# Depthwise-convolution taps moved from the Vector engine to Scalar products and GpSimd adds, with the attention and convolution scratch laid out afresh

A Trainium2 kernel in raw Bass, reviewed for correctness before it was run.

## The reference

~~~python
import jax, jax.numpy as jnp
from jax import lax
import numpy as np
D_MODEL = 2048
BATCH = 1
SEQ = 256
DEPTH = 1
N_HEADS = 16
HEAD_DIM = 128
ATTN_WIDTH = N_HEADS * HEAD_DIM
MOBA_BLOCK = 256
MOBA_TOPK = 3
Q_CHUNK = 64
CONV_WIDTH = 1024
CONV_KERNEL = 31
D_FF = 5632
LN_EPS = 1e-5
DN_ALPHA = (2 * DEPTH) ** 0.25
DN_BETA = (8 * DEPTH) ** -0.25
IN_SPLITS = [ATTN_WIDTH, ATTN_WIDTH, ATTN_WIDTH, 2 * CONV_WIDTH, D_MODEL, D_MODEL]
IN_COLS = sum(IN_SPLITS)
kernel_name = "moba_conformer_gated_hybrid_deepnorm"
def alibi_slopes():
    return jnp.asarray(np.array([2.0 ** (-8.0 * (h + 1) / N_HEADS) for h in range(N_HEADS)], dtype=np.float32))
def layer_norm(x, g, b):
    xf = x.astype(jnp.float32)
    mu = jnp.mean(xf, -1, keepdims=True)
    var = jnp.mean(jnp.square(xf - mu), -1, keepdims=True)
    return ((xf - mu) * lax.rsqrt(var + LN_EPS)).astype(x.dtype) * g + b
def swiglu(x, wg, wu, wd):
    return (jax.nn.silu(x @ wg) * (x @ wu)) @ wd
def moba_attention(q, k, v):
    B, H, S, Dh = q.shape
    L = MOBA_BLOCK
    nb = -(-S // L)
    pad = ((0, 0), (0, 0), (0, nb * L - S), (0, 0))
    kp = jnp.pad(k, pad)
    vp = jnp.pad(v, pad)
    k_blk = kp.reshape(B, H, nb, L, Dh)
    v_blk = vp.reshape(B, H, nb, L, Dh)
    k_mean = jnp.mean(k_blk.astype(jnp.float32), axis=3)
    q_blk = jnp.arange(S) // L
    gate = jnp.einsum('bhsd,bhnd->bhsn', q.astype(jnp.float32), k_mean)
    past = jnp.arange(nb)[None, :] < q_blk[:, None]
    gate = jnp.where(past, gate, -jnp.inf)
    n_sel = min(MOBA_TOPK, nb)
    _, sel_idx = lax.top_k(gate, n_sel)
    sel_valid = jnp.arange(n_sel)[None, :] < q_blk[:, None]
    scale = HEAD_DIM ** -0.5
    slopes = alibi_slopes()
    sl4 = slopes.reshape(1, H, 1, 1)
    sl5 = slopes.reshape(1, H, 1, 1, 1)
    bi = jnp.arange(B)[:, None, None, None]
    hi = jnp.arange(H)[None, :, None, None]
    def chunk(c):
        t0 = c * Q_CHUNK
        t = t0 + jnp.arange(Q_CHUNK)
        q_c = lax.dynamic_slice_in_dim(q, t0, Q_CHUNK, axis=2)
        idx_c = lax.dynamic_slice_in_dim(sel_idx, t0, Q_CHUNK, axis=2)
        val_c = lax.dynamic_slice_in_dim(sel_valid, t0, Q_CHUNK, axis=0)
        k_sel = k_blk[bi, hi, idx_c]
        v_sel = v_blk[bi, hi, idx_c]
        s_sel = idx_c[..., None] * L + jnp.arange(L)
        sc_sel = jnp.einsum('bhqd,bhqnld->bhqnl', q_c, k_sel).astype(jnp.float32) * scale
        sc_sel = sc_sel - sl5 * (t[:, None, None] - s_sel).astype(jnp.float32)
        sc_sel = jnp.where(val_c[:, :, None], sc_sel, -jnp.inf)
        own0 = (t0 // L) * L
        k_own = lax.dynamic_slice_in_dim(kp, own0, L, axis=2)
        v_own = lax.dynamic_slice_in_dim(vp, own0, L, axis=2)
        s_own = own0 + jnp.arange(L)
        sc_own = jnp.einsum('bhqd,bhld->bhql', q_c, k_own).astype(jnp.float32) * scale
        sc_own = sc_own - sl4 * (t[:, None] - s_own[None, :]).astype(jnp.float32)
        sc_own = jnp.where(s_own[None, :] <= t[:, None], sc_own, -jnp.inf)
        scores = jnp.concatenate([sc_sel.reshape(B, H, Q_CHUNK, n_sel * L), sc_own], axis=-1)
        p = jax.nn.softmax(scores, axis=-1)
        p_sel = p[..., :n_sel * L].reshape(B, H, Q_CHUNK, n_sel, L).astype(v.dtype)
        p_own = p[..., n_sel * L:].astype(v.dtype)
        return (jnp.einsum('bhqnl,bhqnld->bhqd', p_sel, v_sel)
                + jnp.einsum('bhql,bhld->bhqd', p_own, v_own))
    outs = lax.map(chunk, jnp.arange(S // Q_CHUNK))
    return outs.transpose(1, 2, 0, 3, 4).reshape(B, H, S, Dh)
def conformer_conv(u, w_dw, b_dw, ln_g, ln_b, w_pw2):
    a, g = jnp.split(u, 2, axis=-1)
    h = a * jax.nn.sigmoid(g)
    h = lax.conv_general_dilated(h, w_dw, window_strides=(1,), padding=[(CONV_KERNEL - 1, 0)],
                                 dimension_numbers=('NWC', 'WIO', 'NWC'),
                                 feature_group_count=CONV_WIDTH) + b_dw
    h = jax.nn.silu(layer_norm(h, ln_g, ln_b))
    return h @ w_pw2
def token_mixer(h, w_in, conv_dw, conv_db, conv_ln_g, conv_ln_b, w_conv_out, w_attn_out, w_out):
    B, S, _ = h.shape
    z = h @ w_in
    q, k, v, u, ga, gc = jnp.split(z, list(np.cumsum(IN_SPLITS)[:-1]), axis=-1)
    to_heads = lambda t: t.reshape(B, S, N_HEADS, HEAD_DIM).transpose(0, 2, 1, 3)
    o = moba_attention(to_heads(q), to_heads(k), to_heads(v))
    y_attn = o.transpose(0, 2, 1, 3).reshape(B, S, ATTN_WIDTH) @ w_attn_out
    y_conv = conformer_conv(u, conv_dw, conv_db, conv_ln_g, conv_ln_b, w_conv_out)
    merged = jax.nn.sigmoid(ga) * y_attn + jax.nn.sigmoid(gc) * y_conv
    return merged @ w_out
def setup_inputs(seed: int = 0) -> dict:
    key = jax.random.key(seed)
    ks = jax.random.split(key, 24)
    f32 = jnp.float32
    nrm = lambda k, shape, s: jax.random.normal(k, shape, f32) * s
    gain = lambda k, n: 1.0 + nrm(k, (DEPTH, n), 0.02)
    bias = lambda k, n: nrm(k, (DEPTH, n), 0.02)
    return {
        "x": jax.random.normal(ks[0], (BATCH, SEQ, D_MODEL), f32),
        "ln1_g": gain(ks[1], D_MODEL), "ln1_b": bias(ks[2], D_MODEL),
        "ffn1_wg": nrm(ks[3], (DEPTH, D_MODEL, D_FF), D_MODEL ** -0.5),
        "ffn1_wu": nrm(ks[4], (DEPTH, D_MODEL, D_FF), D_MODEL ** -0.5),
        "ffn1_wd": nrm(ks[5], (DEPTH, D_FF, D_MODEL), DN_BETA * D_FF ** -0.5),
        "w_in": nrm(ks[6], (DEPTH, D_MODEL, IN_COLS), D_MODEL ** -0.5),
        "conv_dw": nrm(ks[7], (DEPTH, CONV_KERNEL, 1, CONV_WIDTH), CONV_KERNEL ** -0.5),
        "conv_db": bias(ks[8], CONV_WIDTH),
        "conv_ln_g": gain(ks[9], CONV_WIDTH), "conv_ln_b": bias(ks[10], CONV_WIDTH),
        "w_conv_out": nrm(ks[11], (DEPTH, CONV_WIDTH, D_MODEL), DN_BETA * CONV_WIDTH ** -0.5),
        "w_attn_out": nrm(ks[12], (DEPTH, ATTN_WIDTH, D_MODEL), DN_BETA * ATTN_WIDTH ** -0.5),
        "w_out": nrm(ks[13], (DEPTH, D_MODEL, D_MODEL), DN_BETA * D_MODEL ** -0.5),
        "ln2_g": gain(ks[14], D_MODEL), "ln2_b": bias(ks[15], D_MODEL),
        "ffn2_wg": nrm(ks[16], (DEPTH, D_MODEL, D_FF), D_MODEL ** -0.5),
        "ffn2_wu": nrm(ks[17], (DEPTH, D_MODEL, D_FF), D_MODEL ** -0.5),
        "ffn2_wd": nrm(ks[18], (DEPTH, D_FF, D_MODEL), DN_BETA * D_FF ** -0.5),
        "ln3_g": gain(ks[19], D_MODEL), "ln3_b": bias(ks[20], D_MODEL),
    }
def reference(x, ln1_g, ln1_b, ffn1_wg, ffn1_wu, ffn1_wd, w_in, conv_dw, conv_db, conv_ln_g, conv_ln_b,
              w_conv_out, w_attn_out, w_out, ln2_g, ln2_b, ffn2_wg, ffn2_wu, ffn2_wd, ln3_g, ln3_b):
    h = x
    for l in range(DEPTH):
        h = layer_norm(DN_ALPHA * h + 0.5 * swiglu(h, ffn1_wg[l], ffn1_wu[l], ffn1_wd[l]), ln1_g[l], ln1_b[l])
        mix = token_mixer(h, w_in[l], conv_dw[l], conv_db[l], conv_ln_g[l], conv_ln_b[l],
                          w_conv_out[l], w_attn_out[l], w_out[l])
        h = layer_norm(DN_ALPHA * h + mix, ln2_g[l], ln2_b[l])
        h = layer_norm(DN_ALPHA * h + 0.5 * swiglu(h, ffn2_wg[l], ffn2_wu[l], ffn2_wd[l]), ln3_g[l], ln3_b[l])
    return h
_drawn_inputs = setup_inputs
def setup_inputs(seed=0):
    import zlib
    import numpy as np
    out = dict(_drawn_inputs(seed))
    spreads = {}
    factors = {'ln1_g': 2.681,
     'ln1_b': 2.69,
     'conv_db': 8.0,
     'conv_ln_g': 160.699,
     'conv_ln_b': 168.867,
     'ln2_g': 2.757,
     'ln2_b': 2.718,
     'ln3_g': 24.644,
     'ln3_b': 24.365}
    for name, (base, spread) in spreads.items():
        noise = np.random.default_rng([zlib.crc32(name.encode()), seed]).standard_normal(out[name].shape)
        drawn = base * np.exp(spread * noise) if base else spread * noise
        out[name] = __import__('jax').numpy.asarray(drawn.astype(out[name].dtype))
    for name, factor in factors.items():
        out[name] = (out[name] * factor).astype(out[name].dtype)
    return out
~~~

## The kernel before

This version passed the check below.

Parts that the change does not touch are left out, as marked.

~~~python
from contextlib import ExitStack
import numpy as np
import concourse.bass as bass
from concourse import mybir
F32 = mybir.dt.float32
F32R = mybir.dt.float32r
ACT = mybir.ActivationFunctionType
ALU = mybir.AluOpType
AX_X = mybir.AxisListType.X
P = 128
D = 2048
T = 256
TT = T // P
FF = 5632
H = 16
DH = 128
CC = 1024
TAPS = 31
PAD = TAPS - 1
EPS = 1e-5
ALPHA = 2.0 ** 0.25
SCALE = DH ** -0.5
COLS = 512
UK = 2
UNIT = UK * COLS
RAW = 4
SPLIT = 8
SPLIT0 = 2
GROUP = 4
KD = D // P
UD = KD // UK
KF = FF // P
UF = KF // UK
KC = CC // P
UC = KC // UK
NFF = FF // COLS
ND = D // COLS
BLK = COLS // P
HG = 4
NG = H // HG
NORM_ORDER = ((0, 0), (0, 1), (1, 0), (1, 1), (0, 2), (0, 3), (1, 2), (1, 3))
SC = 3 * P
STEP = 32
QD = P // STEP
GK = 4
GW = GK * COLS
SLOTS = 6
RING = 4
PIECES = KD // GK
PLAIN = 8
A11, A21, A12, A22, S1, S2, S3, S4 = range(8)
BX, BY, BZ, BW = range(4)
FULL = ("P1a", "P1b", "D1", "D2", "P5a", "P5b", "P6a", "P3a", "P6b", "P3b", "P7a", "P7b", "D3", "P4a", "P2a", "P2b",
        "D4", "P4b")
FIRST = ("P1", "P5", "P2", "u1", "P6", "u3", "P7", "P3", "g1", "D3", "P4", "g3", "D4")
HALF_SOURCE = {"P1": "qa", "P5": "qa", "P6": "qa", "P4": "qa", "P7": "ra", "P3": "ua", "P2": "ga", "u1": "rb", "u3": "ub",
               "g1": "qb", "g3": "gb"}
FULL_LOADS = {"qa": "P4a", "qb": "P4b", "ra": "P7a", "D1": "D1", "ua": "P3a", "D2": "D2", "rb": "P7b", "ub": "P3b",
              "D3": "D3", "gb": "P2b", "ga": "P2a", "D4": "D4"}
FIRST_LOADS = {"qa": "P4", "ra": "P7", "ua": "P3", "ga": "u3", "rb": "u1", "ub": "u3", "qb": "g1", "D3": "D3", "gb": "g3",
               "D4": "D4"}
WEIGHTS = {"qa": ("g", 0), "qb": ("g", 1), "ga": ("g", 2), "gb": ("g", 3), "ra": ("u", 0), "rb": ("u", 1), "ua": ("u", 2),
           "ub": ("u", 3)}
FULL_SUMS = ("T1a", "T3a", "T2a", "T2b", "T4b")
HALF_SUMS = ("T1", "T3", "T2", "T4")
TAIL = ((9, 0), (9, 1), (10, 0), (10, 1), (10, 2), (10, 3))
TAIL_SEEDS = ((0, 0), (0, 1), (1, 0), (1, 1), (2, 0), (3, 0), (2, 1), (3, 1))
# ... lines 68 to 75 left out
class Groups:
# ... lines 77 to 116 left out
    def slots(self):
        where, wait, count, seen = [], [], [], [0] * SLOTS
        for f in range(2):
            free = {x: n - SLOTS for n, x in enumerate((4, 5, 0, 1, 2, 3) if f else (0, 1, 4, 5, 2, 3))}
            for k in range(self.begin[f][1], self.begin[f + 1][1]):
# ... lines 122 to 126 left out
                free[x] = self.freed[k]
        return where, wait, count
class Segment:
    def __init__(self, before, n, chunks, iters):
# ... lines 131 to 170 left out
def build(nc, stream, groups, xT, x, ln, conv_ln, conv_w, conv_b, consts, out):
    conv_in, first_q, heads, gates, attn_out, conv_out, mix_out = segments()
    G = Groups()
    slot_of, slot_wait, slot_count = G.slots()
    N1 = G.begin[1][0]
    bounce = nc.dram_tensor("bounce", (TT, QD, STEP, QD, BLK, STEP), F32, kind="Internal").ap()
    ctx = ExitStack()
    with ctx:
# ... lines 179 to 240 left out
        sig = mix("sig", [P, 2 * ND, TT, COLS])
        oT_hi = mix("oT_hi", [P, H, T], F32R)
        oT_lo = mix("oT_lo", [P, H, T], F32R)
        qT = mix("qT", [P, HG, T])
        kT = mix("kT", [P, HG, T])
        vt = mix("vt", [P, TT, COLS])
        ch = mix("ch", [P, KC, PAD + T])
        alibi = mix("alibi", [P, SC + H])
        cw = mix("cw", [P, KC * TAPS + KC])
        assert at[0] <= hid_end
        gc_at = hid_at + 4 * ND * TT * COLS
        pr = place("pr", [P, HG, SC], at=gc_at)
        pT = place("pT", [P, HG, SC], at=gc_at + 4 * HG * SC)
        cacc = place("cacc", [P, 2, T], at=gc_at + 8 * HG * SC)
        ln_gb[1] = place("ln2_gb", [P, 2, D], at=x_at + 4 * S1 * 2 * GK * P)
        cT_hi = place("cT_hi", [P, KC, T], F32R, at=x_at)
        cT_lo = place("cT_lo", [P, KC, T], F32R, at=x_at + 4 * KC * T)
        ct = place("ct", [P, TT, CC], at=x_at + 8 * KC * T)
        cgb = place("cgb", [P, 2, CC], at=x_at + 8 * KC * T + 4 * TT * CC)
        acc = ctx.enter_context(nc.psum_tensor("acc", [P, 4, COLS], F32))
        tb = ctx.enter_context(nc.psum_tensor("tb", [P, 4, COLS], F32))
        def sem(name):
            return ctx.enter_context(nc.semaphore(name))
        raw_loaded = [sem(f"raw_loaded{s}") for s in range(RAW)]
        hi_ready = sem("hi_ready")
        lo_ready = sem("lo_ready")
# ... lines 267 to 304 left out
        res_loaded = sem("res_loaded")
        ident_loaded = sem("ident_loaded")
        gb_loaded = sem("gb_loaded")
        cgb_loaded = sem("cgb_loaded")
        alibi_loaded = sem("alibi_loaded")
        cw_loaded = sem("cw_loaded")
        half_ready = sem("half_ready")
        ln_step = sem("ln_step")
        var_ready = sem("var_ready")
        rstd_ready = sem("rstd_ready")
        ln_ready = sem("ln_ready")
        ch_ready = sem("ch_ready")
        conv_step = sem("conv_step")
        qk_ready = sem("qk_ready")
        s_ready = sem("s_ready")
        smax_ready = sem("smax_ready")
        exp_ready = sem("exp_ready")
        p_ready = sem("p_ready")
        pT_ready = sem("pT_ready")
        silu_ready = sem("silu_ready")
        gated = sem("gated")
        merged = sem("merged")
        stored = sem("stored")
        u0_conv = 0
        u0_q = u0_conv + 2
        u0_heads = u0_q + 1
        u1_heads = 2
        u0_gates = u0_heads + 2 * NG
        u1_attn = u1_heads + 2 * NG
        u0_convo = u0_gates + ND - 1
        u0_mix = u0_convo + ND
# ... lines 336 to 344 left out
        TH = 2 + 2 + HG + HG + 2
# ... lines 346 to 349 left out
        HALVES = 2
# ... lines 351 to 392 left out
        def _(sp):
            def load(seg, i, j):
# ... lines 395 to 398 left out
                sp.dma_start(raw[:, seg.raw(j)], src).then_inc(raw_loaded[seg.raw(j)], 16)
            def loads(seg, first=0):
                with sp.Fori(first, seg.iters) as i:
                    for j in range(seg.n):
# ... lines 403 to 414 left out
            def load_half(k, half):
                two = slice(2 * half, 2 * half + 2)
                sp.dma_start(g_raw[slot_of[k]][:, two].rearrange("p k n -> p (k n)"),
                             groups[k, :, half * 2 * COLS:(half + 1) * 2 * COLS]).then_inc(half_loaded[2 * k + half], 16)
            def load_ffn(f, first, last):
                for k in range(first, last):
                    load_group(k)
# ... lines 422 to 448 left out
            load_once(first_q)
            sp.dma_start(alibi[:], consts[:, P:P + SC + H]).then_inc(alibi_loaded, 16)
            sp.dma_start(cw[:, 0:KC * TAPS], conv_w).then_inc(cw_loaded, 16)
            sp.dma_start(cw[:, KC * TAPS:], conv_b).then_inc(cw_loaded, 16)
            loads(heads)
            loads(gates)
# ... lines 455 to 482 left out
        def _(act):
            def hi(seg, i, *units):
                for j in units:
                    v = seg.before(i, j, SPLIT)
# ... lines 487 to 490 left out
                    act.wait_ge(raw_loaded[seg.raw(j)], seg.loaded(i, j))
                    act.activation(w_hi[:, seg.split(j)], raw[:, seg.raw(j)], ACT.Copy).then_inc(hi_ready, 1)
            def tile_full(seg, i, c, last, t):
                if t == 0:
# ... lines 495 to 497 left out
            def block_hi(dst, bank, filled):
                act.wait_ge(tr_full, filled)
                act.activation(dst, tb[:, bank].rearrange("p (b n) -> p b n", b=BLK), ACT.Copy).then_inc(lhs_hi, 1)
            def after_norm(t0, ahead, dst_hi, keep=None):
                def piece_hi(n):
                    t, p = NORM_ORDER[n]
                    block_hi(dst_hi(p, t), 2 * t + p % 2, t0 + n + 1)
                def keep_raw(n):
                    t, p = NORM_ORDER[n]
                    if keep:
                        act.wait_ge(lhs_lo, b_ln2 + n + 1)
                        act.activation(keep(p, t), tb[:, 2 * t + p % 2].rearrange("p (b n) -> p b n", b=BLK),
                                       ACT.Copy).then_inc(s_raw, 1)
                ahead(0)
                piece_hi(0)
# ... lines 513 to 527 left out
            def g_split(n, source):
                if n >= RING:
                    act.wait_ge(g_used, n - RING + 1)
                if N1 <= n < N1 + RING:
                    act.wait_ge(unit_used, max(u for u in range(mix_out.unit(ND - 1, UD)) if (u + SPLIT0) % SPLIT // 2 == n % RING) + 1)
                act.activation(g_hi[:, n % RING], source[:], ACT.Copy).then_inc(g_hi_ready, 1)
            def loaded(k):
                act.wait_ge(g_loaded[slot_of[k]], 16 * loads_before(k))
# ... lines 536 to 541 left out
            def hidden_hi(f, b):
                for t in range(TT):
                    act.wait_ge(hid_in[t], 16 * QD * (trips(f, b) + 1))
                    act.activation(by_step(hT_hi, b, t), h_in[:, t], ACT.Copy).then_inc(h_hi, 1)
            def factors_hi(f):
                for n, s_n in enumerate((S1, S3, S2, S4)):
                    act.wait_ge(s_made, 4 * f + n + 1)
                    act.activation(xF_hi[:, s_n], raw_F[:, s_n], ACT.Copy).then_inc(x_hi, 1)
            def plain_block_rest(f):
                for g in range(4 + f, 8):
# ... lines 552 to 564 left out
            def seed(f, b, name):
# ... lines 566 to 573 left out
                else:
                    act.wait_ge(emptied, TT * (G.row_no[f, b, "D1" if name == "D4" and b < NFF - 1 else "D2"] + 1))
                if j == 0 and f == 0:
                    act.wait_ge(res_loaded, 16)
                if j == 0 and f == 1:
                    act.wait_ge(ln_ready, 18)
                for t, bank in enumerate(row_banks(b, name)):
                    act.activation(bank, res[:, t, c * COLS:(c + 1) * COLS], ACT.Copy,
                                   scale=1.0 if j else ALPHA).then_inc(seeded, 1)
            def empty(f, b, name):
                j, c = rows_of(b)[name]
                act.wait_ge(g_used, G.at[f, b, name] + 1)
                for t, bank in enumerate(row_banks(b, name)):
                    act.activation(res[:, t, c * COLS:(c + 1) * COLS], bank, ACT.Copy).then_inc(emptied, 1)
            def fork(f, b, dst, src, behind):
                act.wait_ge(g_used, G.at[f, b, behind] + 1)
                act.activation(dst, src, ACT.Copy).then_inc(forked, 1)
            def save(f, b, t, behind):
                act.wait_ge(hid_out[t], 16 * trips(f, b))
                fork(f, b, c_sb[:, t], bank_sets[b % 2][:, BX], behind)
            def first_block(f):
                b = 1
                X, Y, Z, W = (tb[:, bank] for bank in (BX, BY, BZ, BW))
# ... lines 597 to 618 left out
            def full_block(f, b):
                X, Y, Z, W = (bank_sets[b % 2][:, bank] for bank in (BX, BY, BZ, BW))
# ... lines 621 to 661 left out
            def hidden_hi_last(f):
                for t in range(TT):
                    act.wait_ge(h_turned, TT * f + t + 1)
                    act.activation(last_hidden(hT_hi, t), last_turn(t), ACT.Copy).then_inc(h_hi, 1)
            def seed_last(f, first, last):
                for c, t in TAIL_SEEDS[first:last]:
                    act.activation(tail_bank(c, t), res[:, t, c * COLS:(c + 1) * COLS], ACT.Copy).then_inc(tail_seeded, 1)
            def tail(f):
                b = NFF - 1
# ... lines 671 to 690 left out
                if f == 0:
                    act.wait_ge(var_ready, 1)
                    for c in (2, 3):
                        act.activation(res[:, 0, c * COLS:(c + 1) * COLS], tail_bank(c, 0), ACT.Copy).then_inc(tail_out, 1)
            def ffn(f):
                plain_block_rest(f)
# ... lines 697 to 702 left out
            for q, blocks in enumerate((slice(0, 2), slice(2, 4), slice(4, 8))):
                act.wait_ge(x_loaded[q], 16)
                act.activation(xF_hi[:, A11:A21 + 1, blocks], x_stage[:, blocks].rearrange("p k (t n) -> p t k n", t=TT),
                               ACT.Copy).then_inc(x_hi, 1)
                for h in ((0,), (1,), (2, 3))[q]:
                    two = slice(2 * (h % 2), 2 * (h % 2) + 2)
                    act.wait_ge(half_loaded[h], 16)
                    act.activation(g_hi[:, h // 2, two], g_raw[slot_of[h // 2]][:, two], ACT.Copy).then_inc(half_hi, 1)
            for p in (2, 3):
                act.wait_ge(x_loaded[p + 1], 16)
                for t in range(TT):
                    act.activation(piece(p, t)[0], x_stage[:, GK * p:GK * (p + 1), t * P:(t + 1) * P],
                                   ACT.Copy).then_inc(x_hi, 1)
                loaded(p)
                g_split(p, g_raw[slot_of[p]])
            ffn(0)
            def conv_block(n):
                for t in range(TT):
                    act.wait_ge(tr_full, t_conv + 2 * n + t + 1)
                    act.activation(ch[:, BLK * n:BLK * (n + 1), PAD + t * P:PAD + (t + 1) * P],
                                   tb[:, t].rearrange("p (b n) -> p b n", b=BLK), ACT.Copy).then_inc(ch_ready, 1)
            def conv_gate(c, last):
                for t in range(TT):
                    tile_full(conv_in, 0, c, last, t)
                    act.activation(act_sb[:, t], acc[:, t], ACT.Sigmoid).then_inc(acc_out[0], 1)
            def conv_ahead(n):
                hi(conv_in, 0, *((0, 1, 2, 3), (4,), (5,), (6,), (7,))[n])
            after_norm(t_ln1, conv_ahead, lambda p, t: xT_hi[:, BLK * p:BLK * (p + 1), t * P:(t + 1) * P])
            hi(conv_in, 0, 8, 9, 10, 11)
            conv_gate(0, UD - 1)
            hi(conv_in, 0, *range(12, 24))
            conv_block(0)
            hi(conv_in, 0, 24, 25, 26, 27)
            conv_gate(2, 3 * UD - 1)
            hi(conv_in, 0, 28, 29, 30, 31)
            hi(first_q, 0, *range(8))
            conv_block(1)
            with act.Fori(0, NG) as g:
                tg = TH * g + t_heads
                hi(heads, g, 0, 1, 2, 3)
                for t in range(TT):
                    if t == 0:
                        act.wait_ge(tile0_full, heads.chunk(g, 0))
                        act.wait_ge(tr_full, tg - TH + 4)
                    else:
                        act.wait_ge(unit_used, heads.unit(g, 0))
                    act.activation(act_sb[:, t], acc[:, t], ACT.Copy).then_inc(acc_out[0], 1)
                hi(heads, g, 4, 5, 6, 7)
                for t in range(TT):
                    act.wait_ge(tr_full, tg + (t + 1))
                    act.activation(qT[:, :, t * P:(t + 1) * P], tb[:, t].rearrange("p (b n) -> p b n", b=HG),
                                   ACT.Copy).then_inc(qk_ready, 1)
                hi(heads, g, 8, 9, 10, 11)
                for t in range(TT):
                    tile_full(heads, g, 0, UD - 1, t)
                    act.activation(act_sb[:, t], acc[:, 2 + t], ACT.Copy).then_inc(acc_out[1], 1)
                hi(heads, g, 12, 13, 14, 15)
                for t in range(TT):
                    act.wait_ge(tr_full, tg + (2 + t + 1))
                    act.activation(kT[:, :, t * P:(t + 1) * P], tb[:, 2 + t].rearrange("p (b n) -> p b n", b=HG),
                                   ACT.Copy).then_inc(qk_ready, 1)
                hi(heads, g, 16, 17, 18, 19)
                for t in range(TT):
                    tile_full(heads, g, 1, 2 * UD - 1, t)
                    act.activation(vt[:, t], acc[:, t], ACT.Copy).then_inc(acc_out[0], 1)
                hi(heads, g, 20, 21, 22, 23)
                act.wait_ge(smax_ready, 3 * g + 3)
                for h in range(HG):
                    for q, cols in enumerate((slice(0, P), slice(P, SC))):
                        n = HG * q + h
                        act.activation(pr[:, h, cols], pr[:, h, cols], ACT.Exp, bias=nmax[:, n:n + 1], scale=SCALE,
                                       accum_out=ssum[:, n:n + 1]).then_inc(exp_ready, 1)
                hi(heads, g, 24, 25, 26, 27)
                for t in range(TT):
                    tile_full(heads, g, 2, 3 * UD - 1, t)
                    act.activation(sig[:, bass.ds(g, 1), t], acc[:, 2 + t:3 + t], ACT.Sigmoid).then_inc(acc_out[1], 1)
                hi(heads, g, 28, 29, 30, 31)
                for h in range(HG):
                    act.wait_ge(tr_full, tg + (8 + h + 1))
                    act.activation(pT[:, h], tb[:, h, 0:SC], ACT.Copy).then_inc(pT_ready, 1)
                for b in range(2):
                    act.wait_ge(tr_full, tg + (12 + b + 1))
                    act.activation(oT_hi[:, bass.ds(4 * g + 2 * b, 2)],
                                   tb[:, b].rearrange("p (h n) -> p h n", h=2), ACT.Copy).then_inc(lhs_hi, 1)
            def conv_out_gate(i):
                for t in range(TT):
                    if t == 0:
                        act.wait_ge(tile0_full, gates.chunk(i - 1, 0))
                    else:
                        act.wait_ge(unit_used, gates.unit(i - 1, 0))
                    act.activation(sig[:, bass.ds(i + (ND - 1), 1), t], acc[:, t:t + 1],
                                   ACT.Sigmoid).then_inc(acc_out[0], 1)
            with act.Fori(1, ND) as i:
                hi(gates, i - 1, 0, 1, 2, 3)
                conv_out_gate(i)
                hi(gates, i - 1, 4, 5, 6, 7)
# ... lines 799 to 835 left out
        def _(dve):
            steps = [0]
            pieces_done = [0]
            def lo(seg, i, *units):
                for j in units:
                    dve.wait_ge(hi_ready, seg.unit(i, j) + 1)
# ... lines 842 to 849 left out
            def block_lo(dst, hi_part, bank, done):
                dve.wait_ge(lhs_hi, done)
                dve.tensor_tensor(dst, tb[:, bank].rearrange("p (b n) -> p b n", b=BLK), f32(hi_part),
                                  ALU.subtract).then_inc(lhs_lo, 1)
            def step(ins):
                ins.then_inc(ln_step, 1)
                steps[0] += 1
                return steps[0]
# ... lines 858 to 861 left out
            def loaded(k):
                dve.wait_ge(g_loaded[slot_of[k]], 16 * (slot_count[k] - sum(slot_of[h] == slot_of[k] for h in range(HALVES))))
            def add(out, a, b):
                dve.tensor_tensor(out[:], a[:], b[:], ALU.add).then_inc(t_ready, 1)
            def lo_group(f, b, name, load):
                g_lo_of(G.at[f, b, name], source(f, b, load))
# ... lines 868 to 871 left out
            def gate_rows(f, b):
                for t in range(TT):
                    dve.wait_ge(gated_ffn, TT * ups(f, b) + t + 1)
                    if b == 0:
                        up_in = acc[:, BW if t else BZ]
                        dve.wait_ge(g_used, G.first[f, 0] + PLAIN)
                        dve.scalar_tensor_tensor(out=act_sb[:, t], in0=act_sb[:, t], scalar=0.5, in1=up_in,
                                                 op0=ALU.mult, op1=ALU.mult).then_inc(multiplied, 1)
                    else:
                        dve.wait_ge(upped, TT * ((NFF - 1) * f + b))
                        dve.scalar_tensor_tensor(out=act_sb[:, t], in0=act_sb[:, t], scalar=0.5, in1=c_sb[:, t],
                                                 op0=ALU.mult, op1=ALU.mult).then_inc(multiplied, 1)
                for t in range(TT):
                    dve.wait_ge(multiplied, TT * ups(f, b) + TT)
# ... lines 886 to 975 left out
            def gate_last(f, t):
# ... lines 977 to 979 left out
                dve.scalar_tensor_tensor(out=act_sb[:, t], in0=act_sb[:, t], scalar=0.5, in1=c_sb[:, t],
                                         op0=ALU.mult, op1=ALU.mult).then_inc(multiplied, 1)
            def hidden_lo_last(f):
                for t in range(TT):
# ... lines 984 to 1038 left out
            def add_rows(t, cols, seg, i, uses):
                tile_full(seg, i, 0, seg.n - 1, t)
                dve.scalar_tensor_tensor(out=res[:, t, cols], in0=res[:, t, cols], scalar=ALPHA, in1=acc[:, t],
                                         op0=ALU.mult, op1=ALU.add).then_inc(acc_out[0], 1)
            def row_stats(t, c, cols, use):
                dve.wait_ge(acc_out[0], 2 * use + t + 1)
                return dve.bn_stats(stats[:, t, c], res[:, t, cols])
            def finish_stats(t, last, groups):
                dve.wait_ge(ln_step, step(last))
                done = step(dve.bn_aggr(mv[:, t], stats[:, t, 0:groups].rearrange("p a b -> p (a b)")))
                dve.wait_ge(ln_step, done)
                dve.tensor_scalar(var_eps[:, t], mv[:, t, 1:2], EPS, None, ALU.add).then_inc(var_ready, 1)
            def norm_pieces(t, pieces, gb, source=None):
                marks = []
# ... lines 1053 to 1061 left out
                for p, mark in zip(pieces, marks):
                    cols = slice(p * COLS, (p + 1) * COLS)
                    dve.wait_ge(ln_step, mark)
                    dve.scalar_tensor_tensor(out=res[:, t, cols], in0=act_sb[:, p % 2], scalar=rstd[:, t],
                                             in1=gb[:, 1, cols], op0=ALU.mult, op1=ALU.add).then_inc(ln_ready, 1)
            last_cols = slice((ND - 1) * COLS, D)
            def norm(n, b0, ahead, last_rows, dst):
# ... lines 1069 to 1164 left out
                piece_lo(6)
                piece_lo(7)
                rs[0] += 2
            def to_xT(p, t):
                blocks, cols = slice(BLK * p, BLK * (p + 1)), slice(t * P, (t + 1) * P)
                return xT_hi[:, blocks, cols], xT_lo[:, blocks, cols]
            norm_first(ln_gb[0])
            def conv_value(c, last, use):
                for t in range(TT):
                    dve.wait_ge(acc_out[0], 2 * use + t + 1)
                    tile_full(conv_in, 0, c, last, t)
                    dve.tensor_tensor(act_sb[:, t], act_sb[:, t], acc[:, 2 + t], ALU.mult).then_inc(acc_out[1], 1)
            dve.memset(ch[:, :, 0:PAD], 0.0).then_inc(conv_step, 2)
            lo(conv_in, 0, *range(8, 20))
            conv_value(1, 2 * UD - 1, u0_conv)
            lo(conv_in, 0, *range(20, 32))
            lo(first_q, 0, 0, 1, 2, 3)
            conv_value(3, 4 * UD - 1, u0_conv + 1)
            lo(first_q, 0, 4, 5, 6, 7)
            dve.wait_ge(ch_ready, 4)
            dve.wait_ge(cw_loaded, 32)
            dve.wait_ge(alibi_loaded, 16)
            NT = 2 * TAPS
            with dve.Fori(0, NG) as g:
                tg = TH * g + t_heads
                def taps(first, count):
                    for n in range(first, min(first + count, NT)):
                        k, j = n % 2, n // 2
                        rows = ch[:, bass.ds(2 * g + k, 1), j:j + T].rearrange("p a n -> p (a n)")
                        w = cw[:, bass.ds(2 * TAPS * g + (k * TAPS + j), 1)]
                        dve.wait_ge(conv_step, NT * g + (n + 1))
                        if j == 0:
                            ins = dve.tensor_scalar(cacc[:, k], rows, w, cw[:, bass.ds(2 * g + (KC * TAPS + k), 1)],
                                                    ALU.mult, ALU.add)
                        else:
                            ins = dve.scalar_tensor_tensor(out=rows if j == TAPS - 1 else cacc[:, k], in0=rows,
                                                           scalar=w, in1=cacc[:, k], op0=ALU.mult, op1=ALU.add)
                        ins.then_inc(conv_step, 1)
                for j in range(20):
                    lo(heads, g, j)
                    taps(2 * j, 2)
                for h in range(HG):
                    dve.wait_ge(tr_full, tg + (4 + h + 1))
                    dve.scalar_tensor_tensor(out=pr[:, h], in0=alibi[:, 0:SC],
                                             scalar=alibi[:, bass.ds(HG * g + (SC + h), 1)],
                                             in1=tb[:, h, 0:SC], op0=ALU.mult, op1=ALU.add).then_inc(s_ready, 1)
                dve.wait_ge(s_ready, HG * g + HG)
                dve.tensor_reduce(smax[:, 0:HG], pr[:, :, 0:P], AX_X, ALU.max).then_inc(smax_ready, 1)
                dve.tensor_reduce(smax[:, HG:2 * HG], pr[:, :, P:SC], AX_X, ALU.max).then_inc(smax_ready, 1)
                dve.wait_ge(smax_ready, 3 * g + 2)
                dve.tensor_scalar(nmax[:], smax[:], -SCALE, None, ALU.mult).then_inc(smax_ready, 1)
                for j in range(20, 24):
                    lo(heads, g, j)
                    taps(2 * j, 2)
                lo(heads, g, 24)
                dve.wait_ge(exp_ready, 2 * HG * g + 2 * HG)
                dve.reciprocal(rsum[:], ssum[:]).then_inc(p_ready, 1)
                dve.wait_ge(p_ready, (2 * HG + 1) * g + 1)
                for h in range(HG):
                    for q, cols in enumerate((slice(0, P), slice(P, SC))):
                        n = HG * q + h
                        dve.tensor_scalar(pr[:, h, cols], pr[:, h, cols], rsum[:, n:n + 1], None,
                                          ALU.mult).then_inc(p_ready, 1)
                taps(48, 2)
                for j in range(25, 32):
                    lo(heads, g, j)
                    taps(2 * j, 2)
                for b in range(2):
                    two = bass.ds(4 * g + 2 * b, 2)
                    dve.wait_ge(lhs_hi, 2 * g + (b_heads + b + 1))
                    dve.tensor_tensor(oT_lo[:, two], tb[:, b].rearrange("p (h n) -> p h n", h=2), f32(oT_hi[:, two]),
                                      ALU.subtract).then_inc(lhs_lo, 1)
            with dve.Fori(0, ND - 1) as i:
                lo(gates, i, *range(UD))
            def attn_rows(i):
                for t in range(TT):
                    tile_full(attn_out, i - 1, 0, UD - 1, t)
                    g = sig[:, bass.ds(i - 1, 1), t]
                    dve.tensor_tensor(g, g, acc[:, 2 + t:3 + t], ALU.mult).then_inc(acc_out[1], 1)
            lo(attn_out, 0, 0, 1, 2, 3, 4, 5)
            dve.wait_ge(cgb_loaded, 32)
            for t in range(TT):
# ... lines 1247 to 1261 left out
                dve.scalar_tensor_tensor(out=ct[:, t], in0=ct[:, t], scalar=rstd[:, t], in1=cgb[:, 1],
                                         op0=ALU.mult, op1=ALU.add).then_inc(ln_ready, 1)
            rs[0] += 2
            pieces_done[0] += 2
# ... lines 1266 to 1277 left out
            def merge(c):
                for t in range(TT):
                    tile_full(conv_out, 0, c, UC * (c + 1) - 1, t)
                    dve.tensor_tensor(sig[:, ND + c, t], sig[:, ND + c, t], acc[:, t], ALU.mult).then_inc(acc_out[0], 1)
                for t in range(TT):
                    dve.wait_ge(acc_out[0], 2 * (u0_convo + c) + t + 1)
                    dve.tensor_tensor(sig[:, c, t], sig[:, c, t], sig[:, ND + c, t], ALU.add).then_inc(merged, 1)
            def merged_lo(c):
                for t in range(TT):
# ... lines 1287 to 1327 left out
        def _(pool):
            nc.gpsimd.memset(minus_half[:], -0.5).then_inc(half_ready, 1)
            pool.wait_ge(half_ready, 1)
            def hidden_out(f, b):
                for t in range(TT):
                    pool.wait_ge(squared, TT * trips(f, b) + t + 1)
                    pool.dma_start(bounce[t].rearrange("a p c b n -> (a p) (c b n)"),
                                 h_sq[:, t].rearrange("p c b n -> p (c b n)")).then_inc(hid_out[t], 16)
            def hidden_in(f, b):
                for t in range(TT):
                    pool.wait_ge(hid_out[t], 16 * (trips(f, b) + 1))
                    for c in range(QD):
                        pool.dma_start(h_in[STEP * c:STEP * (c + 1), t].rearrange("p a b n -> p a (b n)"),
                                     bounce[t, :, :, c].rearrange("a p b n -> p a (b n)")).then_inc(hid_in[t], 16)
            def add_from_hbm(f, b, onto, name, ready):
                k = G.load_at[f, b, name]
                pool.dma_start(out=source(f, b, onto)[:].rearrange("p k n -> p (k n)"), in_=groups[k],
                               accum_op=ALU.add).then_inc(ready, 16)
            def round_trips(f):
                for b in range(NFF - 1):
                    if is_full(b + 1):
                        pool.wait_ge(g_lo_ready, lo_count(G.at[f, b + 1, "P1b"]))
                        add_from_hbm(f, b + 1, "qb", "rb", t1b_ready)
                    hidden_out(f, b)
                    hidden_in(f, b)
                    if is_full(b + 1):
                        k = G.load_at[f, b + 1, "rb"]
                        pool.wait_ge(g_loaded[slot_of[k]], 16 * (slot_count[k] - sum(slot_of[h] == slot_of[k] for h in range(HALVES))))
                        add_from_hbm(f, b + 1, "rb", "ub", t3b_ready)
                        pool.wait_ge(g_lo_ready, lo_count(G.at[f, b + 1, "P6a"]))
                        add_from_hbm(f, b + 1, "qa", "ga", t4a_ready)
            round_trips(0)
            for n in range(4 * TT):
                if n == 3 * TT:
                    round_trips(1)
                pool.wait_ge(var_ready, n + 1)
                nc.gpsimd.tensor_tensor(rstd[:, n % TT], var_eps[:, n % TT], minus_half[:],
                                        ALU.pow).then_inc(rstd_ready, 1)
        @block.tensor
        def _(pe):
            def product(out_ap, x, k, rows, s, b, begin, end):
                cols = slice(b * COLS, (b + 1) * COLS)
                pe.matmul(out_ap, x[0][:, k, rows], w_hi[:, s, cols], start=begin, stop=False)
                pe.matmul(out_ap, x[0][:, k, rows], w_lo[:, s, cols], start=False, stop=False)
                return pe.matmul(out_ap, x[1][:, k, rows], w_hi[:, s, cols], start=False, stop=end)
            def groups_of(n):
                size = (n - 1) % GROUP + 1
                return [range(0, size)] + [range(j, j + GROUP) for j in range(size, n, GROUP)]
            def chunk(seg, i, j0, n, pair, x, use, groups=None, after={}, ready={}):
                for units in groups or groups_of(n):
                    for t in range(TT):
                        rows = slice(t * P, (t + 1) * P)
                        if units[0] == 0:
                            v = 2 * use + (t - 1)
# ... lines 1382 to 1477 left out
            def first_block(f):
                b = 1
                X, Y, Z, W = (tb[:, bank] for bank in (BX, BY, BZ, BW))
# ... lines 1481 to 1496 left out
            def full_block(f, b):
                X, Y, Z, W = (bank_sets[b % 2][:, bank] for bank in (BX, BY, BZ, BW))
# ... lines 1499 to 1592 left out
            def turn_conv(n):
                for t in range(TT):
                    pe.wait_ge(acc_out[1], 2 * n + t + 1)
                    if n == 1:
                        pe.wait_ge(ch_ready, t + 1)
                    turn_act(t, t)
            after, ready = turns_behind(0, b_ln1)
# ... lines 1600 to 1604 left out
            chunk(first_q, 0, 0, UD, 0, xT, u0_q, after={(3, 0): lambda: turn_conv(1)})
            pe.wait_ge(ch_ready, 4)
            with pe.Fori(0, NG) as g:
                def turn_q():
# ... lines 1609 to 1626 left out
                def outputs():
                    pe.wait_ge(pT_ready, HG * g + HG)
                    for h in range(HG):
                        o = tb[:, h // 2, (h % 2) * T:(h % 2 + 1) * T]
                        cols = slice(h * DH, (h + 1) * DH)
                        pe.matmul(o, vt[:, 0, cols], pT[:, h, 0:T], start=True, stop=False)
                        mm = pe.matmul(o[:, P:T], vt[:, 1, cols], pT[:, h, T:SC], start=False, stop=True)
                        if h % 2 == 1:
                            mm.then_inc(tr_full, 1)
                chunk(heads, g, 0, UD, 1, xT, 2 * g + u1_heads, after={(3, 0): turn_q})
                chunk(heads, g, UD, UD, 0, xT, 2 * g + u0_heads, after={(3, 0): turn_k, (7, 0): scores})
                chunk(heads, g, 2 * UD, UD, 1, xT, 2 * g + (u1_heads + 1))
                chunk(heads, g, 3 * UD, UD, 0, xT, 2 * g + (u0_heads + 1), after={(3, 0): turn_p, (3, 1): outputs})
            with pe.Fori(0, ND - 1) as i:
                chunk(gates, i, 0, UD, 0, xT, i + u0_gates)
            def turn_conv_out():
                pe.wait_ge(conv_step, 2 * TAPS * NG + 2)
                for t in range(TT):
                    for half in range(2):
                        turn(2 * t + half, [ch[:, BLK * half + n, PAD + t * P:PAD + (t + 1) * P] for n in range(BLK)])
            def turn_conv_rows():
                for t in range(TT):
                    pe.wait_ge(silu_ready, t + 1)
                    for half in range(2):
                        turn(2 * t + half, [ct[:, t, half * COLS + n * P:half * COLS + (n + 1) * P] for n in range(BLK)])
            chunk(attn_out, 0, 0, UD, 1, oT, u1_attn, ready={(0, 0): wait_lhs(b_convt)}, after={(3, 0): turn_conv_out})
            chunk(attn_out, 1, 0, UD, 1, oT, u1_attn + 1, after={(3, 0): turn_conv_rows})
            with pe.Fori(2, ND) as i:
                chunk(attn_out, i, 0, UD, 1, oT, i + u1_attn)
# ... lines 1656 to 1704 left out
def kernel(**inputs):
# ... lines 1706 to 1721 left out
    args = [nc.dram_tensor(f"in_{n}", a.shape, mybir.dt.from_np(a.dtype), kind="ExternalInput").ap()
            for n, a in arrays.items()]
    out = nc.dram_tensor("out_0", (T, D), F32, kind="ExternalOutput").ap()
# ... lines 1725 to 1728 left out
~~~

## The change

The change takes the 31-tap depthwise convolution off the Vector engine, which is busy with the low-part weight splits during the heads loop. The Scalar engine forms each tap's product for a pair of channel blocks, one tap behind a weight split, tap 0 straight into `cacc` and the others into a two-deep `taps` buffer. GpSimd adds the products into `cacc` and writes the last sum back into `ch`. Room for `taps` comes from letting `pT` share the bytes of `pr`, and the semaphores `tap_ready` and `tap_added` replace `conv_step`.

~~~diff
--- before.py
+++ after.py
@@ -249,10 +249,11 @@
         cw = mix("cw", [P, KC * TAPS + KC])
         assert at[0] <= hid_end
         gc_at = hid_at + 4 * ND * TT * COLS
         pr = place("pr", [P, HG, SC], at=gc_at)
-        pT = place("pT", [P, HG, SC], at=gc_at + 4 * HG * SC)
-        cacc = place("cacc", [P, 2, T], at=gc_at + 8 * HG * SC)
+        pT = place("pT", [P, HG, SC], at=gc_at)
+        cacc = place("cacc", [P, 2, T], at=gc_at + 4 * HG * SC)
+        taps = place("taps", [P, 2, 2, T], at=gc_at + 4 * HG * SC + 8 * T)
         ln_gb[1] = place("ln2_gb", [P, 2, D], at=x_at + 4 * S1 * 2 * GK * P)
         cT_hi = place("cT_hi", [P, KC, T], F32R, at=x_at)
         cT_lo = place("cT_lo", [P, KC, T], F32R, at=x_at + 4 * KC * T)
         ct = place("ct", [P, TT, CC], at=x_at + 8 * KC * T)
@@ -313,9 +314,10 @@
         var_ready = sem("var_ready")
         rstd_ready = sem("rstd_ready")
         ln_ready = sem("ln_ready")
         ch_ready = sem("ch_ready")
-        conv_step = sem("conv_step")
+        tap_ready = sem("tap_ready")
+        tap_added = sem("tap_added")
         qk_ready = sem("qk_ready")
         s_ready = sem("s_ready")
         smax_ready = sem("smax_ready")
         exp_ready = sem("exp_ready")
@@ -736,48 +738,69 @@
             conv_gate(2, 3 * UD - 1)
             hi(conv_in, 0, 28, 29, 30, 31)
             hi(first_q, 0, *range(8))
             conv_block(1)
+            act.wait_ge(ch_ready, 4)
+            act.wait_ge(cw_loaded, 32)
             with act.Fori(0, NG) as g:
                 tg = TH * g + t_heads
-                hi(heads, g, 0, 1, 2, 3)
+                def tap(j):
+                    for k in range(2):
+                        rows = ch[:, bass.ds(2 * g + k, 1), j:j + T].rearrange("p a n -> p (a n)")
+                        w = cw[:, bass.ds(2 * TAPS * g + (k * TAPS + j), 1)]
+                        if j == 0:
+                            if k == 0:
+                                act.wait_ge(tap_added, PAD * g + 1)
+                            ins = act.activation(cacc[:, k], rows, ACT.Identity, bias=cw[:, bass.ds(2 * g + (KC * TAPS + k), 1)],
+                                                 scale=w)
+                        else:
+                            if k == 0 and j > 2:
+                                act.wait_ge(tap_added, PAD * g + (j - 1))
+                            ins = act.activation(taps[:, j % 2, k], rows, ACT.Copy, scale=w)
+                        ins.then_inc(tap_ready, 1)
+                def hi_taps(*units):
+                    for j in units:
+                        hi(heads, g, j)
+                        if j < TAPS:
+                            tap(j)
+                hi_taps(0, 1, 2, 3)
                 for t in range(TT):
                     if t == 0:
                         act.wait_ge(tile0_full, heads.chunk(g, 0))
                         act.wait_ge(tr_full, tg - TH + 4)
                     else:
                         act.wait_ge(unit_used, heads.unit(g, 0))
                     act.activation(act_sb[:, t], acc[:, t], ACT.Copy).then_inc(acc_out[0], 1)
-                hi(heads, g, 4, 5, 6, 7)
+                hi_taps(4, 5, 6, 7)
                 for t in range(TT):
                     act.wait_ge(tr_full, tg + (t + 1))
                     act.activation(qT[:, :, t * P:(t + 1) * P], tb[:, t].rearrange("p (b n) -> p b n", b=HG),
                                    ACT.Copy).then_inc(qk_ready, 1)
-                hi(heads, g, 8, 9, 10, 11)
+                hi_taps(8, 9, 10, 11)
                 for t in range(TT):
                     tile_full(heads, g, 0, UD - 1, t)
                     act.activation(act_sb[:, t], acc[:, 2 + t], ACT.Copy).then_inc(acc_out[1], 1)
-                hi(heads, g, 12, 13, 14, 15)
+                hi_taps(12, 13, 14, 15)
                 for t in range(TT):
                     act.wait_ge(tr_full, tg + (2 + t + 1))
                     act.activation(kT[:, :, t * P:(t + 1) * P], tb[:, 2 + t].rearrange("p (b n) -> p b n", b=HG),
                                    ACT.Copy).then_inc(qk_ready, 1)
-                hi(heads, g, 16, 17, 18, 19)
+                hi_taps(16, 17, 18, 19)
                 for t in range(TT):
                     tile_full(heads, g, 1, 2 * UD - 1, t)
                     act.activation(vt[:, t], acc[:, t], ACT.Copy).then_inc(acc_out[0], 1)
-                hi(heads, g, 20, 21, 22, 23)
+                hi_taps(20, 21, 22, 23)
                 act.wait_ge(smax_ready, 3 * g + 3)
                 for h in range(HG):
                     for q, cols in enumerate((slice(0, P), slice(P, SC))):
                         n = HG * q + h
                         act.activation(pr[:, h, cols], pr[:, h, cols], ACT.Exp, bias=nmax[:, n:n + 1], scale=SCALE,
                                        accum_out=ssum[:, n:n + 1]).then_inc(exp_ready, 1)
-                hi(heads, g, 24, 25, 26, 27)
+                hi_taps(24, 25, 26, 27)
                 for t in range(TT):
                     tile_full(heads, g, 2, 3 * UD - 1, t)
                     act.activation(sig[:, bass.ds(g, 1), t], acc[:, 2 + t:3 + t], ACT.Sigmoid).then_inc(acc_out[1], 1)
-                hi(heads, g, 28, 29, 30, 31)
+                hi_taps(28, 29, 30, 31)
                 for h in range(HG):
                     act.wait_ge(tr_full, tg + (8 + h + 1))
                     act.activation(pT[:, h], tb[:, h, 0:SC], ACT.Copy).then_inc(pT_ready, 1)
                 for b in range(2):
@@ -1173,37 +1196,19 @@
                 for t in range(TT):
                     dve.wait_ge(acc_out[0], 2 * use + t + 1)
                     tile_full(conv_in, 0, c, last, t)
                     dve.tensor_tensor(act_sb[:, t], act_sb[:, t], acc[:, 2 + t], ALU.mult).then_inc(acc_out[1], 1)
-            dve.memset(ch[:, :, 0:PAD], 0.0).then_inc(conv_step, 2)
+            dve.memset(ch[:, :, 0:PAD], 0.0).then_inc(tap_added, 1)
             lo(conv_in, 0, *range(8, 20))
             conv_value(1, 2 * UD - 1, u0_conv)
             lo(conv_in, 0, *range(20, 32))
             lo(first_q, 0, 0, 1, 2, 3)
             conv_value(3, 4 * UD - 1, u0_conv + 1)
             lo(first_q, 0, 4, 5, 6, 7)
-            dve.wait_ge(ch_ready, 4)
-            dve.wait_ge(cw_loaded, 32)
             dve.wait_ge(alibi_loaded, 16)
-            NT = 2 * TAPS
             with dve.Fori(0, NG) as g:
                 tg = TH * g + t_heads
-                def taps(first, count):
-                    for n in range(first, min(first + count, NT)):
-                        k, j = n % 2, n // 2
-                        rows = ch[:, bass.ds(2 * g + k, 1), j:j + T].rearrange("p a n -> p (a n)")
-                        w = cw[:, bass.ds(2 * TAPS * g + (k * TAPS + j), 1)]
-                        dve.wait_ge(conv_step, NT * g + (n + 1))
-                        if j == 0:
-                            ins = dve.tensor_scalar(cacc[:, k], rows, w, cw[:, bass.ds(2 * g + (KC * TAPS + k), 1)],
-                                                    ALU.mult, ALU.add)
-                        else:
-                            ins = dve.scalar_tensor_tensor(out=rows if j == TAPS - 1 else cacc[:, k], in0=rows,
-                                                           scalar=w, in1=cacc[:, k], op0=ALU.mult, op1=ALU.add)
-                        ins.then_inc(conv_step, 1)
-                for j in range(20):
-                    lo(heads, g, j)
-                    taps(2 * j, 2)
+                lo(heads, g, *range(20))
                 for h in range(HG):
                     dve.wait_ge(tr_full, tg + (4 + h + 1))
                     dve.scalar_tensor_tensor(out=pr[:, h], in0=alibi[:, 0:SC],
                                              scalar=alibi[:, bass.ds(HG * g + (SC + h), 1)],
@@ -1212,24 +1217,18 @@
                 dve.tensor_reduce(smax[:, 0:HG], pr[:, :, 0:P], AX_X, ALU.max).then_inc(smax_ready, 1)
                 dve.tensor_reduce(smax[:, HG:2 * HG], pr[:, :, P:SC], AX_X, ALU.max).then_inc(smax_ready, 1)
                 dve.wait_ge(smax_ready, 3 * g + 2)
                 dve.tensor_scalar(nmax[:], smax[:], -SCALE, None, ALU.mult).then_inc(smax_ready, 1)
-                for j in range(20, 24):
-                    lo(heads, g, j)
-                    taps(2 * j, 2)
-                lo(heads, g, 24)
+                lo(heads, g, *range(20, 25))
                 dve.wait_ge(exp_ready, 2 * HG * g + 2 * HG)
                 dve.reciprocal(rsum[:], ssum[:]).then_inc(p_ready, 1)
                 dve.wait_ge(p_ready, (2 * HG + 1) * g + 1)
                 for h in range(HG):
                     for q, cols in enumerate((slice(0, P), slice(P, SC))):
                         n = HG * q + h
                         dve.tensor_scalar(pr[:, h, cols], pr[:, h, cols], rsum[:, n:n + 1], None,
                                           ALU.mult).then_inc(p_ready, 1)
-                taps(48, 2)
-                for j in range(25, 32):
-                    lo(heads, g, j)
-                    taps(2 * j, 2)
+                lo(heads, g, *range(25, 32))
                 for b in range(2):
                     two = bass.ds(4 * g + 2 * b, 2)
                     dve.wait_ge(lhs_hi, 2 * g + (b_heads + b + 1))
                     dve.tensor_tensor(oT_lo[:, two], tb[:, b].rearrange("p (h n) -> p h n", h=2), f32(oT_hi[:, two]),
@@ -1355,10 +1354,19 @@
                         pool.wait_ge(g_loaded[slot_of[k]], 16 * (slot_count[k] - sum(slot_of[h] == slot_of[k] for h in range(HALVES))))
                         add_from_hbm(f, b + 1, "rb", "ub", t3b_ready)
                         pool.wait_ge(g_lo_ready, lo_count(G.at[f, b + 1, "P6a"]))
                         add_from_hbm(f, b + 1, "qa", "ga", t4a_ready)
+            def add_taps():
+                for g in range(NG):
+                    for j in range(1, TAPS):
+                        pool.wait_ge(tap_ready, 2 * TAPS * g + 2 * (j + 1))
+                        pool.wait_ge(tap_added, PAD * g + j)
+                        out = ch[:, 2 * g:2 * g + 2, PAD:PAD + T] if j == PAD else cacc[:]
+                        nc.gpsimd.tensor_tensor(out, cacc[:], taps[:, j % 2], ALU.add).then_inc(tap_added, 1)
             round_trips(0)
             for n in range(4 * TT):
+                if n == TT:
+                    add_taps()
                 if n == 3 * TT:
                     round_trips(1)
                 pool.wait_ge(var_ready, n + 1)
                 nc.gpsimd.tensor_tensor(rstd[:, n % TT], var_eps[:, n % TT], minus_half[:],
@@ -1639,9 +1647,9 @@
                 chunk(heads, g, 3 * UD, UD, 0, xT, 2 * g + (u0_heads + 1), after={(3, 0): turn_p, (3, 1): outputs})
             with pe.Fori(0, ND - 1) as i:
                 chunk(gates, i, 0, UD, 0, xT, i + u0_gates)
             def turn_conv_out():
-                pe.wait_ge(conv_step, 2 * TAPS * NG + 2)
+                pe.wait_ge(tap_added, PAD * NG + 1)
                 for t in range(TT):
                     for half in range(2):
                         turn(2 * t + half, [ch[:, BLK * half + n, PAD + t * P:PAD + (t + 1) * P] for n in range(BLK)])
             def turn_conv_rows():
~~~

## The check

The check is the build for the chip, then a run in the instruction-level simulator with its race detector on. The run must end, and the outputs must be finite and agree with the reference within bounds. The ways it can end:

A. it passes
B. a data race: two accesses to the same memory (SBUF, PSUM or DRAM) that nothing orders, a PSUM bank conflict among them
C. a semaphore race: a wait that different increments can meet, or an increment or clear that is not ordered with a wait and can change what the wait sees
D. deadlock or hang: instructions wait on each other for ever, whether the build finds the cycle, the simulator stops, or the run times out
E. NaN or inf turns up in an output or on the way
F. wrong values: finite, but they differ from the reference by more than the check allows
G. a read of memory that was never written or still holds another tile's data, or an access out of bounds
H. the build refuses the kernel: no space, an operand or instruction that the hardware rules do not allow, or a check of the builder such as low-precision accumulation
I. the chip stops the program with an error

## The review, before the run

**`tap_added` and `tap_ready` counts.** The memset gives 1. Add j of trip g then brings `tap_added` to 1 + 30g + j.
- Tap 0 waits for `PAD * g + 1`, which is the last add of the trip before, or the memset when g = 0. So `cacc` is free, and both halves of `taps` are too.
- Tap j > 2 waits for `PAD * g + (j - 1)`, which is add j-2, the last reader of `taps[:, j % 2]`.
- GpSimd waits for `2 * TAPS * g + 2 * (j + 1)`, meaning both products of tap j, and for `PAD * g + j`, meaning its own previous add.
- GpSimd cannot increment before the memset, since its first wait needs 1. The memset and the adds therefore never compete for one wait.
- The final count is 121, and PE waits for `PAD * NG + 1` = 121.

**Deadlock.** GpSimd waits only on ACT, itself and DVE's memset inside `add_taps`. In its taps ACT waits only on older adds and the memset. `add_taps` sits at n == TT, after the first norm's two `rstd` values and before the convolution's. No cycle appears.

**`ch`.** Add 30 overwrites the two channel blocks after all 62 products of the trip. ACT waits for `ch_ready` 4, `cw_loaded` 32 and, at tap 0, the memset. PE transposes only after count 121. Safe.

**`pT` over `pr`.** ACT writes `pT[:, h]` after `tr_full` reaches `tg + (8 + h + 1)`, when head h's block of `pr` has been transposed. In the next trip DVE writes `pr[:, h]` after that trip's scores, which PE issues after `outputs()`. Safe.

**Shapes and numerics.** `cacc[:]`, `taps[:, j % 2]` and the `ch` slice are all [P, 2, T] in fp32. Only the rounding of multiply then add changes. `Identity` with bias and scale operands and `Copy` with a scale operand fit the ACTIVATE form.

**Scratch against `sig`: the least trusted place.** `gc_at` is `hid_at + 4 * ND * TT * COLS`, so this scratch appears to lie on `sig[:, ND:]`, assuming `sig` starts at `hid_at`. One index of `sig` is 4096 bytes. Offsets from `gc_at`:
- `pr` and `pT`: 0 to 6143.
- `cacc`: 6144 to 8191, exactly `sig[:, 5, 1]`.
- `taps`: 8192 to 12287, exactly `sig[:, 6]`.

`conv_out_gate(i)` writes `sig[:, i + (ND - 1)]` from ACT, so i = 2 writes over `cacc` and i = 3 over `taps`. It waits only on `tile0_full` or `unit_used`, which PE increments.

Before the change DVE owned `cacc`. Its taps preceded `lo(gates, ...)` in DVE order, PE needed those low parts, and so the gate's PE wait covered the taps.

Now the last users are on GpSimd. ACT's last wait on them is tap 30 of g = 3: 90 + 29 = 119, which proves add 28. Add 29 (reads and writes `cacc`, reads `taps[:, 1]`) and add 30 (reads `cacc` and `taps[:, 0]`) are not covered.

Paths from GpSimd back to ACT:
- The wait for 121 in `turn_conv_out` is on PE in `attn_out` chunk 0, after the gates loop. The gate tiles for i = 2 and 3 come from gates chunks 0 and 1, which PE runs before that wait.
- DVE no longer waits on any tap semaphore.
- GpSimd's next signal is `rstd_ready` for the convolution norm, later still.

No path orders adds 29 and 30 before ACT's sigmoid writes. In time the two short adds probably finish well before a gates chunk does, so values would likely be right. A detector that follows semaphore order should still report write-after-read and write-after-write on these bytes. A `tap_added` wait for 121 on ACT before `conv_out_gate(2)` would close it.

`conv_out_gate(1)` covers only `pr`/`pT` bytes, and its `tile0_full` comes after `outputs()`. Safe.

**First use of the scratch.** ACT reaches tap 0 of g = 0 after waits that follow the first FFN's PE, DVE and DMA work. It looks safe, though the FFN layout is not shown.

Chances: A 0.19, B 0.72, C 0.02, D 0.02, E 0.01, F 0.01, G 0.01, H 0.02, I 0.00.

Forecast: B

## The result

The version failed with a data race.

~~~text
RaceCondition: Single-core race (core 0)
WRITE(sig_84) without proper synchronization with prior op READ(cacc_95) which is Pool instruction #255, but this WRITE is only synchronized with Pool instructions through #253.
Prior Instruction I-8049 :  PL TensorTensor wait:S[tap_added]>=120 out=[dt.float32@ch_90_set+1746:[[2288, 128], [286, 2], [1, 256]]] in=[dt.float32@cacc_95_set:[[512, 128], [1, 512]], dt.float32@taps_96_set:[[1024, 128], [1, 512]]] op=AluOpType.add  update:S[tap_added]++1
Current Instruction I-3763 : ACT Activation out=[dt.float32@sig_84_set:R[Activation_tmp_3761][[8192, 128], [1, 512]]] in=[dt.float32@acc_set+512:[[2048, 128], [1, 512]], 0, 1, 0] func=ActivationFunctionType.Sigmoid  update:S[acc_out0]++1
~~~

## The repair

A later version passed the same check. Against the failing version:

~~~diff
--- before.py
+++ after.py
@@ -809,18 +809,19 @@
                                    tb[:, b].rearrange("p (h n) -> p h n", h=2), ACT.Copy).then_inc(lhs_hi, 1)
             def conv_out_gate(i):
                 for t in range(TT):
                     if t == 0:
                         act.wait_ge(tile0_full, gates.chunk(i - 1, 0))
                     else:
                         act.wait_ge(unit_used, gates.unit(i - 1, 0))
                     act.activation(sig[:, bass.ds(i + (ND - 1), 1), t], acc[:, t:t + 1],
                                    ACT.Sigmoid).then_inc(acc_out[0], 1)
+            act.wait_ge(tap_added, PAD * NG + 1)
             with act.Fori(1, ND) as i:
                 hi(gates, i - 1, 0, 1, 2, 3)
                 conv_out_gate(i)
                 hi(gates, i - 1, 4, 5, 6, 7)
             hi(attn_out, 0, 0, 1, 2, 3)
             conv_out_gate(ND)
             hi(attn_out, 0, 4, 5, 6, 7)
             hi(attn_out, 1, 0, 1, 2, 3)
             for t in range(TT):
~~~

## Why

**The shared bytes.** The scratch begins at `gc_at = hid_at + 4 * ND * TT * COLS`. With `sig` starting at `hid_at`, that is the start of `sig[:, 4]`. The line placing `sig` there is not printed, but the message's overlap agrees with it.

After the change `cacc` sits at offset `4 * HG * SC` = 6144 and ends at 8191. One index of `sig` is 4096 bytes, so `cacc` is exactly `sig[:, 5, 1]`. `taps` follows at 8192 to 12287, which is `sig[:, 6]`.

**The two accesses.** The prior instruction waits for `tap_added` >= 120, reads `cacc` and `taps`, and writes `ch`. In `add_taps` the wait is `PAD * g + j`, so 120 is 90 + 30. This is add 30 of trip g = 3, the last add.

The current instruction is an ACT Sigmoid from `acc` at element 512, which is `acc[:, 1]`, into `sig`. That is `conv_out_gate` with t = 1. With the layout above, only i = 2 writes `sig[:, 5, 1]`.

**Why nothing orders them.**
- ACT's last wait on the adds is at tap 30 of g = 3: `act.wait_ge(tap_added, PAD * g + (j - 1))`, which is 90 + 29 = 119. The memset gives 1 and add j of trip g gives 1 + 30g + j, so 119 proves only add 28.
- Adds 29 and 30 remain open. The message's "#255" against "through #253" is a gap of two and agrees, if the two adds are numbered consecutively.
- The gate itself waits only on `tile0_full` or `unit_used`, which by their use PE increments (those lines are left out).
- PE's only printed wait on the adds is `pe.wait_ge(tap_added, PAD * NG + 1)` in `turn_conv_out`. It runs inside `attn_out` chunk 0, after PE's whole `gates` loop, so it is too late for gate i = 2.
- DVE waits on no tap semaphore any more.

Before the change the taps ran on DVE and came before `lo(gates, i, *range(UD))` in DVE's order. By the names, PE's gates products use those low parts, so the PE increment also implied that the taps were done. That version passed. PE's wait for the low parts is among the lines left out. Moving the adds to GpSimd took the last user of `cacc` off this chain.

**The repair.** One line before the loop of gates, `act.wait_ge(tap_added, PAD * NG + 1)`, waits for 121, which is 1 + 4 × 30. ACT then starts no sigmoid of `conv_out_gate` until add 30 of the last trip is complete. This covers `cacc` at i = 2 and also `taps` at i = 3, which has the same gap but was not the pair reported.

It cures the fault rather than silencing the check, because it adds the missing order on the completion of the last reader. It cannot close a cycle with GpSimd: the last adds need only ACT's taps, which come earlier in ACT's order, and older adds.

**What has no part in it.** The repaired version passed with no other line changed. The counts of `tap_ready` and `tap_added`, `pT` sharing bytes with `pr`, the write-back into `ch` and the PE wait for 121 all stayed as they were.

**Not settled.** No run shows whether the outputs of the failing version would have been right. No run shows what the added wait costs in time either, nor whether a wait placed just before the second gate would be cheaper (not run).

## On a chip

It could do harm: if GpSimd fell behind, the sigmoid would overwrite `cacc` before the last add read it, or add 29 would overwrite a finished gate, giving silent wrong values. The Trainium skill, "Trainium Architecture — The Big Picture", says the engines run in parallel and synchronize only through semaphores, and no wait in the code orders these two. Whether the timing ever lets it happen is shown by nothing, since two short adds would have to outlast the products before the second gate's tile.

## The review in hindsight

The review forecast B and named the pair that the tool reported. The deciding step was to ask what ACT's last wait actually proves: "tap 30 of g = 3: 90 + 29 = 119, which proves add 28." Together with the byte arithmetic that put `cacc` on `sig[:, 5, 1]`, this left adds 29 and 30 uncovered.

It then looked for an indirect order and closed each path: PE's wait for 121 comes after the gates loop, DVE no longer waits on a tap semaphore, and the next GpSimd signal is later still. It also explained why `cacc` on `sig`'s bytes had been safe while DVE owned the taps.

The start of `sig` was marked as an assumption and the run bears it out. The repair that it proposed, a wait for 121 on ACT before the second gate, is in substance the one that passed; the review put it one gate later. There is no real flaw to name.

## What to carry to other kernels

When work moves to another engine, list every buffer it touches and find who next reads or writes the same bytes, under any name. An order that used to come free from the old engine's program order and its later increments must be given again, for example by a wait, unless another chain of waits already gives it or the bytes are no longer shared. In a two-deep buffer whose producer waits just for its slot to be free, the last such wait proves nothing past the consumer two steps back, so some other wait has to cover the final consumers before the memory is reused. A wait for the full count on one engine does not protect a writer on another engine that runs ahead of it.
